# A change to a kernel

A Trainium2 kernel in raw Bass. Each change is traced through the code before it is run; then its result is given, and at the end why.

## The inputs

From the reference program:

~~~python
D_MODEL = 2048
BATCH = 1
SEQ = 512
DEPTH = 1
DEC_BATCH = 8
DEC_SEQ = 8
PAST_LEN = 4096
PAGE_SIZE = 128
HEAD_DIM = 128
N_Q_HEADS = 8
N_KV_HEADS = 2
ATTN_W = N_Q_HEADS * HEAD_DIM
KV_W = N_KV_HEADS * HEAD_DIM
LRU_W = D_MODEL // 2
N_LRU_BLOCKS = 8
LRU_BLOCK = LRU_W // N_LRU_BLOCKS
CONV_W = 4
LRU_C = 8.0
MIX_W = ATTN_W + LRU_W
IN_W = ATTN_W + 2 * KV_W + 2 * LRU_W
D_FF = 4 * D_MODEL
WINDOW = 128
ATTN_BLOCK = WINDOW
N_BUCKETS = 32
MAX_DISTANCE = 128
N_META = 16
EPS = 1e-6
kernel_name = "hymba_griffin_swa_sink_hybrid_step"
_drawn_inputs = setup_inputs
def setup_inputs(seed: int = 0) -> dict:
    key = jax.random.key(seed)
    ks = jax.random.split(key, 32)
    f32 = jnp.float32
    def nrm(k, shape, scale):
        return jax.random.normal(k, shape, f32) * scale
    kv_buf = min(WINDOW, PAST_LEN)
    u = jax.random.uniform(ks[15], (DEPTH, LRU_W), f32, 0.9, 0.999)
    a0 = u ** (1.0 / LRU_C)
    lru_lambda = jnp.log(a0) - jnp.log1p(-a0)
    return {
        "x_prompt": nrm(ks[0], (BATCH, SEQ, D_MODEL), 1.0),
        "x_sample": nrm(ks[1], (DEC_BATCH, DEC_SEQ, D_MODEL), 1.0),
        "cache_k_win": nrm(ks[2], (DEPTH, DEC_BATCH, kv_buf, N_KV_HEADS, HEAD_DIM), 1.0),
        "cache_v_win": nrm(ks[3], (DEPTH, DEC_BATCH, kv_buf, N_KV_HEADS, HEAD_DIM), 1.0),
        "state_conv": nrm(ks[4], (DEPTH, DEC_BATCH, CONV_W - 1, LRU_W), 1.0),
        "state_lru": nrm(ks[5], (DEPTH, DEC_BATCH, LRU_W), 0.5),
        "meta_tokens": nrm(ks[6], (N_META, D_MODEL), 1.0),
        "norm_mix_g": 1.0 + nrm(ks[7], (DEPTH, D_MODEL), 0.02),
        "w_in": nrm(ks[8], (DEPTH, D_MODEL, IN_W), D_MODEL ** -0.5),
        "conv_w": nrm(ks[9], (DEPTH, CONV_W, LRU_W), CONV_W ** -0.5),
        "conv_b": nrm(ks[10], (DEPTH, LRU_W), 0.01),
        "w_gate_a": nrm(ks[11], (DEPTH, N_LRU_BLOCKS, LRU_BLOCK, LRU_BLOCK), LRU_BLOCK ** -0.5),
        "b_gate_a": nrm(ks[12], (DEPTH, LRU_W), 0.01),
        "w_gate_x": nrm(ks[13], (DEPTH, N_LRU_BLOCKS, LRU_BLOCK, LRU_BLOCK), LRU_BLOCK ** -0.5),
        "b_gate_x": nrm(ks[14], (DEPTH, LRU_W), 0.01),
        "lru_lambda": lru_lambda,
        "attn_sinks": nrm(ks[16], (DEPTH, N_Q_HEADS), 1.0),
        "rel_bias": nrm(ks[17], (N_BUCKETS, N_Q_HEADS), 0.5),
        "attn_out_g": 1.0 + nrm(ks[18], (DEPTH, ATTN_W), 0.02),
        "rec_out_g": 1.0 + nrm(ks[19], (DEPTH, LRU_W), 0.02),
        "w_out": nrm(ks[20], (DEPTH, MIX_W, D_MODEL), MIX_W ** -0.5),
        "norm_mlp_g": 1.0 + nrm(ks[21], (DEPTH, D_MODEL), 0.02),
        "w_up": nrm(ks[22], (DEPTH, D_MODEL, D_FF), D_MODEL ** -0.5),
        "w_down": nrm(ks[23], (DEPTH, D_FF, D_MODEL), D_FF ** -0.5),
        "final_norm_g": 1.0 + nrm(ks[24], (D_MODEL,), 0.02),
    }
def setup_inputs(seed=0):
    import zlib
    import numpy as np
    out = dict(_drawn_inputs(seed))
    spreads = {}
    factors = {'b_gate_a': 24.069,
     'b_gate_x': 8.0,
     'attn_sinks': 8.0,
     'attn_out_g': 72.186,
     'rec_out_g': 68.452,
     'norm_mlp_g': 13.315,
     'final_norm_g': 22.616}
    for name, (base, spread) in spreads.items():
        noise = np.random.default_rng([zlib.crc32(name.encode()), seed]).standard_normal(out[name].shape)
        drawn = base * np.exp(spread * noise) if base else spread * noise
        out[name] = __import__('jax').numpy.asarray(drawn.astype(out[name].dtype))
    for name, factor in factors.items():
        out[name] = (out[name] * factor).astype(out[name].dtype)
    return out
~~~

## The kernel

This version passes the check below. Parts that the changes do not touch are left out, as marked.

~~~python
from contextlib import ExitStack
import numpy as np
import concourse.bass as bass
from concourse import mybir
F32 = mybir.dt.float32
F32R = mybir.dt.float32r
ALU = mybir.AluOpType
ACT = mybir.ActivationFunctionType
AX = mybir.AxisListType
P = 128
D_MODEL = 2048
SEQ = 512
META = 16
DEC_B = 8
DEC_T = 8
HEADS = 8
KV = 2
GQ = HEADS // KV
WINDOW = 128
LRU_W = 1024
NB = LRU_W // P
CONV_W = 4
HIST = CONV_W - 1
D_FF = 4 * D_MODEL
BUCKETS = 32
EPS = 1e-6
TP = META + SEQ
TS = DEC_B * DEC_T
T = TP + TS
HALF = T // 2
TA = T - META
HA = TA // 2
KT = D_MODEL // P
BANK = 512
SEQ_S = HIST + DEC_T
CONV_IN = HIST + TP + DEC_B * SEQ_S
LT = CONV_IN - HIST
LH = LT // 2
# ... lines 39 to 44 stand in the diff
SLABS_QKV = (HEADS + 2 * KV) * 2
SLABS_IN = SLABS_REC + SLABS_QKV
SLABS_OUT = KT * 2
S_OUT = SLABS_IN
SLABS = SLABS_IN + SLABS_OUT
G_OUT = 2 * NB + HEADS + 2 * KV
G_MLP = G_OUT + 2 * KT
NORM_X, NORM_ALL = (0, T), (META, TA)
NORM_HALF = [(0, HA), (HA, HA)]
SCALE = 128 ** -0.5
MASKED = -1e30
GY = 384
GYR = 16
GELU_C = float(np.sqrt(2.0 / np.pi))
GELU_K = 0.044715 ** 0.5
_COLS = [("g_mix", KT), ("conv_w", CONV_W * NB), ("conv_b", NB), ("b_a", NB), ("b_x", NB), ("lam", NB),
         ("g_att", HEADS), ("g_rec", NB), ("g_mlp", KT), ("g_fin", KT), ("sink_p", HEADS), ("sink_s", KV),
         ("h0", NB * DEC_B * HIST), ("hist", (NB + 1) * DEC_B * HIST)]
COL = {}
_at = 0
for _n, _w in _COLS:
# ... lines 66 to 71 stand in the diff
UP = D_FF // (2 * P)
DEPTH = KT // 2
DOWN = UP + DEPTH - 1
TILES2 = UP + DOWN
QSLOTS = DEPTH + 1
HW = HA
CW = 4 * HW
def window(v):
    if v < UP:
        return list(range(DEPTH))
    t = v - UP
    return list(range(max(0, t - DEPTH + 1), min(t + 1, UP)))
UP_SLOT = [8, 0, 1, 5, 2, 3, 4, 6]
EARLY = 4
TURN = 4
def quad_at(v, j):
    return UP_SLOT[j] if v < UP else (DEPTH - 1 + j) % QSLOTS
def quad_number(v, j):
    return j if v < UP else DEPTH + j
SUMMED = range(1, DEPTH + 1)
def diffs_before(n):
    return 3 * (n - sum(DEPTH + j < n for j in SUMMED))
FIN_BANKS = [(3, 1), (7, 5)]
X_OPERAND = [0, 1, 2, 5, 4, 3, 6]
SEEDED = [1, 2, 5, 6]
W_FREED = [5, 6, 7, 3]
W_AT = [0]
for _v in range(TILES2):
# ... lines 100 to 105 left out
for _v in range(TILES2):
# ... lines 107 to 109 left out
    elif _t > UP:
# ... lines 111 to 127 left out
        self.eng, self.sem, self.base, self.k = eng, sem, 0, 0
# ... lines 129 to 136 left out
def hymba_layer(nc, weights, x_t, params, consts, rel_bias, onehot, gy_mask, w_gates, cache_kt, cache_v,
# ... lines 138 to 159 left out
    blocks_at = region(6 * SLAB * 4)
    t2_at = region(SLAB * 4)
    pairs_at = region(3 * 2 * SLAB * 4)
# ... lines 163 to 169 left out
    ring_at = blocks_at + 3 * SLAB * 4
    w_raw = sb("w_raw", [RAW, SLAB], F32, ring_at)
    ring_at += RAW * SLAB * 4
    w_hi = [sb(f"w_hi{i}", [SLAB_K, P], F32R, ring_at + SLAB * 4 * o) for i, o in enumerate((2, 1, 5, 6))]
    w_lo = [sb(f"w_lo{i}", [SLAB_K, P], F32R, ring_at + SLAB * 4 * o) for i, o in enumerate((3, 4, 0, 7))]
    par = small("par", [NPAR])
# ... lines 176 to 186 left out
    blk = sb("blk", [6, SLAB], F32, blocks_at)
    w_t2 = sb("w_t2", [SLAB], F32, t2_at)
    w_pair = sb("w_pair", [3, 2, SLAB_K, P], F32R, pairs_at)
# ... lines 190 to 223 left out
    x_raw = sb("x_raw", [KT, T], F32, reg_x)
# ... lines 225 to 234 left out
    hs = sb("hs", [LT], F32, reg_x + 8 * LB)
    kv = sb("kv", [2 * KV, T], F32, reg_x + (KT - 2 * KV) * TILE)
    at = reg_x
    v_tok = sb("v_tok", [6, KV, P], F32, at)
    bias_s = sb("bias_s", [2, KV, P + TS], F32, at + 6144)
    q_s = sb("q_s", [KV, 2 * P], F32, at + 6144 + 3072)
    bias_p = sb("bias_p", [HEADS, 2 * P], F32, at + 6144 + 3072 + 2048)
    assert 19456 + 8192 <= (KT - 2 * KV) * TILE and 9 * LB <= (KT - 2 * KV) * TILE
    rec = sb("rec", [NB, T], F32, reg_h)
    q = sb("q", [HEADS, T], F32, reg_h + NB * TILE)
    ck = sb("ck", [DEC_B, KV, P], F32, reg_a)
    cv = sb("cv", [DEC_B, KV, P], F32, reg_a + 8192)
    probs = [sb("probs0", [GQ, 2 * P], F32, at + 19456), sb("probs1", [GQ, 2 * P], F32, at + 19456 + 4096),
             sb("probs2", [GQ, 2 * P], F32, reg_a + 8 * TILE)]
    probs_t = sb("probs_t", [2, GQ, P], F32, reg_a + 8 * TILE + 4096)
    assert 16384 <= 8 * TILE
    half_out = sb("half_out", [T], F32, stage_at)
    oneh = sb("oneh", [GY], F32, reg_h + NB * TILE)
    relb = sb("relb", [HEADS], F32, reg_h + NB * TILE + 4 * GY)
    gym = sb("gym", [GY], F32, reg_h + NB * TILE + 4 * GY + 32)
    gy = sb("gy", [GY], F32, reg_h + NB * TILE + 8 * GY + 32)
    ps = ctx.enter_context(nc.psum_tensor("ps", [P, 8, BANK], F32))
    def sem(name):
        return ctx.enter_context(nc.semaphore(name))
    raw_landed = [sem(f"raw_landed{i}") for i in range(RAW)]
    x_landed = [sem(f"x_landed{i}") for i in range(8)]
    h_landed = [sem(f"h_landed{i}") for i in range(4)]
    par_landed = sem("par_landed")
# ... lines 263 to 268 stand in the diff
    hi_ready = sem("hi_ready")
    lo_ready = sem("lo_ready")
    slab_used = sem("slab_used")
    group_out = sem("group_out")
    xhi_ready = sem("xhi_ready")
    xlo_ready = sem("xlo_ready")
    rec_lo_ready = sem("rec_lo_ready")
    x_squared = sem("x_squared")
    x_added = sem("x_added")
    sums_ready = sem("sums_ready")
    root_ready = sem("root_ready")
    var_ready = sem("var_ready")
    diag_ready = sem("diag_ready")
    spread_ready = sem("spread_ready")
    sp_atanh = sem("sp_atanh")
    rb_ready = sem("rb_ready")
    gy_ps_ready = sem("gy_ps_ready")
    gy_ready = sem("gy_ready")
    sp_exp = sem("sp_exp")
    sp_ready = sem("sp_ready")
    hist_ready = sem("hist_ready")
    pads_ready = sem("pads_ready")
    tap0_ready = sem("tap0_ready")
    conv_ready = sem("conv_ready")
    xr_kept = sem("xr_kept")
    gates_ready = sem("gates_ready")
    g_squared = sem("g_squared")
    g_poly = sem("g_poly")
# ... lines 297 to 358 left out
    def col(name, i=0, n=1):
        a = COL[name][0]
        return par[:, a + i:a + i + n]
    def dcol(name, i):
        return par[:, bass.ds(i + COL[name][0], 1)]
# ... lines 364 to 395 left out
        return quad_in[:, 0, :, :] if EARLY < n < DEPTH and n % 2 else diff[:, :, :]
    def quad_formed(v):
        if v == UP - 12:
            return DEPTH
        if UP <= v < 2 * UP - 1:
            return DEPTH + v - UP + 1
        return None
    def upper_formed(v):
        if v == UP - 12:
            return DEPTH
        if UP + 2 <= v < 2 * UP - 1:
            return DEPTH + v - UP + 1
        return None
    def diff_formed(v):
        if v == UP - 1:
            return DEPTH + 1
        return None if v == UP else quad_formed(v)
    def blk_wait(eng, v, b):
        eng.wait_ge(blk_landed[(4 * v + b) % 6], 16 * ((4 * v + b) // 6 + 1))
    block = ctx.enter_context(nc.Block())
    @block.sync
    def _(sp):
        def raw_load(i, slot, wait):
            if wait:
                sp.wait_ge(hi_ready, i * RAW + (slot - 1))
                sp.wait_ge(lo_ready, i * RAW + (slot - 1))
            sp.dma_start(w_raw[:, slot, :], weights_v[i, slot]).then_inc(raw_landed[slot], 16)
        weights_v = weights.rearrange("(i j) p n -> i j p n", j=RAW)
# ... lines 424 to 440 stand in the diff
        x_load(7)
        sp.dma_start(gate_w[:, :, :], w_gates[0]).then_inc(gate_landed, 16)
        with sp.Fori(2, SLABS // RAW) as i:
            for j in range(RAW):
                raw_load(i, j, True)
        def w_load(v, b):
            if v >= TILES2:
                return
            g = 4 * v + b
            if g >= 6:
                vo, bo = divmod(g - 6, 4)
                sp.wait_ge(wl_ready, 7 * vo + W_FREED[bo])
            elif g == 3:
                sp.wait_ge(hi_ready, SLABS)
                sp.wait_ge(lo_ready, SLABS)
            elif g == 5:
                sp.wait_ge(slab_used, SLABS)
            n = P * P * len(window(v))
            at = W_AT[v] + b * n
            sp.dma_start(w_block(v, b), w_mlp[at:at + n].rearrange("(p n) -> p n", p=P)).then_inc(blk_landed[g % 6], 16)
        def home_flat(v):
            return home(v).rearrange("p b n -> p (b n)")
        def store_hid(v):
            sp.wait_ge(hid_squared, v + 1)
            sp.dma_start(hid_dram[v], home_flat(v)).then_inc(home_stored[HOME[v]], 16)
        def store_sum(v):
            sp.wait_ge(evac, EV[v + 1])
            sp.dma_start(h_dram[(v - UP) % DEPTH], home_flat(v)).then_inc(home_stored[HOME[v]], 16)
# ... lines 469 to 563 left out
    def _(pe):
        def products(slot, k, buf, kk, first, last, meta=False):
            c0, width = (0, HALF) if meta else (META, HA)
            wh, wl = w_hi[slot][:, k, :], w_lo[slot][:, k, :]
            bank = AHEAD if buf is None else 2 * buf
            for part, (w, lo) in enumerate(((wh, 0), (wh, 1), (wl, 0))):
                for half in range(2):
                    ins = nc.tensor.matmul(ps[:, bank + half, 0:width], w,
                                           act_tile(lo, kk)[:, c0 + half * width:c0 + (half + 1) * width],
                                           start=first and part == 0, stop=last and part == 2)
            return ins
        def slab(s, slot, buf, k0, first, last, ready=None, meta=False):
            pe.wait_ge(hi_ready, s + 1)
            pe.wait_ge(lo_ready, s + 1)
            for k in range(SLAB_K):
                if ready is not None:
                    ready(k)
                ins = products(slot, k, buf, k0 + k, first and k == 0, last and k == SLAB_K - 1, meta)
# ... lines 582 to 590 left out
                                           start=j == 0, stop=j == len(parts) - 1)
            ins.then_inc(sums_ready, 1)
        def spread(n, width=TA, bank=5):
            pe.wait_ge(diag_ready, n + 1)
            for i, c in enumerate(range(0, width, BANK)):
                w = min(BANK, width - c)
                ins = nc.tensor.matmul(ps[:, bank + i, 0:w], ones, diag[:, c:c + w], start=True, stop=True)
            ins.then_inc(spread_ready, 1)
        def spread_half(src, bank):
            nc.tensor.matmul(ps[:, bank, 0:HW], ones, src, start=True, stop=True).then_inc(spread_ready, 1)
        def xready(k):
            pe.wait_ge(xhi_ready, k + 1)
            pe.wait_ge(xlo_ready, k + 1)
        def gates(n):
            pe.wait_ge(conv_ready, n + 1)
            pe.wait_ge(gate_landed, (n + 1) * 16)
            banks = (0, 1, 6, 7) if isinstance(n, int) and n == 0 else (4, 5, 6, 7)
            for gi in range(2):
                for half in range(2):
                    ins = nc.tensor.matmul(ps[:, banks[2 * gi + half], 0:LH], gate_w[:, gi, :],
                                           xc[:, half * LH:(half + 1) * LH], start=True, stop=True)
            ins.then_inc(gates_ready, 1)
        def x_sums():
            pe.wait_ge(con_landed, 16)
            pe.wait_ge(x_added, KT - 1)
            token_sums(acc, cols=NORM_X)
        def x_spread():
            pe.wait_ge(diag_ready, 1)
# ... lines 619 to 625 stand in the diff
                nc.tensor.matmul(ps[0:HEADS, 6, 0:GY], relb[0:BUCKETS, :], oneh[0:BUCKETS, :],
                                 start=True, stop=True).then_inc(gy_ps_ready, 1)
            for b in range(2):
                s = k // SLAB_K * 2 + b
# ... lines 630 to 635 stand in the diff
                    x_spread()
                ins = products(s, k % SLAB_K, b, k, k == 0, k == KT - 1, b == 0)
                if k % SLAB_K == SLAB_K - 1:
                    ins.then_inc(slab_used, 1)
        def gates_within(k):
            if k == SLAB_K - 1:
                gates(0)
        slab(4, 0, None, 0, True, False, ready=gates_within, meta=True)
        slab(5, 1, None, 8, False, True, meta=True)
        group(3, 6, 2, 1)
        gates(1)
        with pe.Fori(2, NB) as n:
            group(n * 2, n * 4, 0, 0, meta=True)
            group(n * 2 + 1, n * 4 + 2, 2, 1)
            gates(n)
        with pe.Fori(0, KV) as j:
            group(j * 2 + 2 * NB, j * 4 + SLABS_REC, 0, 0, meta=True)
            group(j * 2 + 2 * NB + 1, j * 4 + SLABS_REC + 2, 2, 1, meta=True)
        g0, s0 = 2 * NB + 2 * KV, SLABS_REC + 4 * KV
        pe.wait_ge(group_out, g0 - 1)
        slab(s0, 0, 0, 0, True, False)
        pe.wait_ge(rec_added, NB)
        token_sums(acc)
        pe.wait_ge(group_out, 2 * NB + 2 * KV)
        pe.wait_ge(tanh_x, NB)
        for b in range(SEQ // P):
            for g in range(KV):
                i = b * KV + g
# ... lines 664 to 773 left out
        def bank_free(v, i):
# ... lines 775 to 777 left out
            elif v >= UP and i in SEEDED:
                pe.wait_ge(seeded, 4 * (v - UP) + SEEDED.index(i) + 1)
            elif i == 0:
                pe.wait_ge(s1_ready, v)
            elif i == 2:
# ... lines 783 to 842 left out
                ins = nc.tensor.matmul(ps[:, 7, at:at + 1], src[:, c:c + P], ones[:, 0:1], start=opens and t == 0, stop=True,
                                       skip_group_check=True)
            return ins
        pe.wait_ge(fin_squared, 8)
        column_sums(fin_last[:, 0, :], 0, True)
        pe.wait_ge(fin_summed, 1)
        column_sums(fin_sum[:, 0, :], 0)
        column_sums(fin_sum[:, 1, :], 1)
        pe.wait_ge(fin_squared, 9)
        column_sums(fin_last[:, 2, :], 1)
        pe.wait_ge(fin_squared, 10)
        column_sums(fin_last[:, 3, :], 1)
        pe.wait_ge(fin_squared, 11)
        column_sums(fin_last[:, 1, :], 0).then_inc(sums_ready, 1)
        for half in (1, 0):
            pe.wait_ge(diag_ready, 6 - half)
            for bank in FIN_BANKS[half]:
                spread_half(fin_diag[:, half, :], bank)
    @block.scalar
    def _(act):
        def w_high(s, slot, free=True):
            act.wait_ge(raw_landed[slot % RAW], s * 8 + (16 - 8 * (slot % RAW)))
            if free:
                act.wait_ge(slab_used, s - (RING - 1))
            nc.scalar.activation(w_hi[slot][:, :, :], w_raw[:, slot % RAW, :].rearrange("p (k n) -> p k n", k=SLAB_K),
                                 ACT.Copy).then_inc(hi_ready, 1)
        def root(n, blocks=5, at=nrm):
            act.wait_ge(var_ready, n + 1)
# ... lines 871 to 877 stand in the diff
        def square_x(k):
            if k >= 3:
# ... lines 880 to 886 stand in the diff
            if k == KT - 1:
                square_x(k)
# ... lines 889 to 897 stand in the diff
        act.wait_ge(gy_ready, 1)
        act.dma_start(gy_dram.ap(), gy[0:HEADS, :].rearrange("h (o y) -> h o y", o=1).to_broadcast([HEADS, GYR, GY]))\
            .then_inc(gy_stored, 16)
        def tap0(n):
            act.wait_ge(group_out, n * 2 + 1)
            act.wait_ge(hist_ready, n + 1)
            nc.scalar.activation(xc[:, :], xp[:, 0:LT], ACT.Identity, bias=dcol("conv_b", n),
                                 scale=dcol("conv_w", n)).then_inc(tap0_ready, 1)
        def square_rec(n):
            act.wait_ge(rec_ready, n + 1)
            if not isinstance(n, int):
                act.wait_ge(rec_added, n)
            nc.scalar.activation(sq[:, 0, META:T], live_at(rec_f, n), ACT.Square).then_inc(rec_squared, 1)
        def gelu_and_gates(n):
            act.wait_ge(group_out, n * 2 + 2)
            nc.scalar.activation(gel_t[:, :], gel[:, :], ACT.Square, scale=GELU_K).then_inc(g_squared, 1)
            act.wait_ge(g_poly, n + 1)
            nc.scalar.activation(gel_t[:, :], gel_t[:, :], ACT.Tanh, scale=GELU_C).then_inc(g_tanh, 1)
        def gates(n):
            act.wait_ge(gates_ready, n + 1)
            a_ps, x_ps = ps[:, 4:6, 0:LH], ps[:, 6:8, 0:LH]
            if isinstance(n, int):
                act.wait_ge(sp_ready, 1)
                a_ps = ps[:, 0:2, 0:LH]
            nc.scalar.activation(t_a[:, :].rearrange("p (h n) -> p h n", h=2), a_ps, ACT.Tanh,
                                 bias=half_b[:, 0, bass.ds(n, 1)], scale=0.5).then_inc(tanh_a, 1)
            nc.scalar.activation(t_x[:, :].rearrange("p (h n) -> p h n", h=2), x_ps, ACT.Tanh,
                                 bias=half_b[:, 1, bass.ds(n, 1)], scale=0.5).then_inc(tanh_x, 1)
# ... lines 926 to 930 left out
        def rec_block(n):
            def high(i):
                w_high(n * 4 + i, i % RING)
# ... lines 934 to 955 left out
        for i in range(8):
            w_high(SLABS_REC + 4 + i, i % RING)
# ... lines 958 to 972 left out
        nc.scalar.activation(v_tok[:, 1:5, :, :].rearrange("p b g d -> p (b g d)").rearrange("p (c n) -> p c n", c=2),
                             ps[:, 4:6, :], ACT.Copy).then_inc(v_copied, 1)
        nc.scalar.activation(v_tok[0:META, 0, :, :], ps[0:META, 6, 0:KV * P].rearrange("p (g d) -> p g d", g=KV),
                             ACT.Copy).then_inc(v_copied, 1)
        nc.scalar.activation(v_tok[0:TS, 5, :, :], ps[0:TS, 7, 0:KV * P].rearrange("p (g d) -> p g d", g=KV),
                             ACT.Copy).then_inc(v_copied, 1)
# ... lines 979 to 981 left out
        with act.Fori(SLABS_REC // 4 + KV, SLABS_IN // 4 - 1) as j:
            for i in range(4):
                w_high(j * 4 + 4 + i, i)
# ... lines 985 to 1000 left out
        def pt_copy(u):
# ... lines 1002 to 1005 left out
            if kind == "prompt" and i > 0:
                nc.scalar.activation(probs_t[:, :, :, :], ps[:, 0:2, :].rearrange("p c (h n) -> p c h n", h=GQ),
                                     ACT.Copy).then_inc(pt_copied, 1)
            elif kind == "prompt":
                nc.scalar.activation(probs_t[0:META, 0, :, :], ps[0:META, 0, :].rearrange("p (h n) -> p h n", h=GQ),
                                     ACT.Copy).then_inc(act_step, 1)
                nc.scalar.activation(probs_t[:, 1, :, :], ps[:, 1, :].rearrange("p (h n) -> p h n", h=GQ),
                                     ACT.Copy).then_inc(pt_copied, 1)
            else:
                nc.scalar.activation(probs_t[:, 0, 0, :], ps[:, 0, 0:P], ACT.Copy).then_inc(act_step, 1)
                nc.scalar.activation(probs_t[0:TS, 1, 0, :], ps[0:TS, 1, 0:P], ACT.Copy).then_inc(pt_copied, 1)
        def out(u):
            kind, i, g = UNITS[u]
            act.wait_ge(o_ready, u + 1)
            if kind == "prompt":
                nc.scalar.activation(q[:, g * GQ:(g + 1) * GQ, META + i * P:META + (i + 1) * P],
                              ps[:, 2 + u % 2, 0:GQ * P].rearrange("p (h n) -> p h n", h=GQ), ACT.Copy).then_inc(o_copied, 1)
            else:
                c0 = TP + 32 * i
                nc.scalar.activation(q[:, g * GQ:(g + 1) * GQ, c0:c0 + 32].rearrange("p h (b t) -> p b h t", b=4),
                              ps[:, 2 + u % 2, 0:P].rearrange("p (b h t) -> p b h t", b=4, h=GQ), ACT.Copy).then_inc(o_copied, 1)
        w_high(SLABS_IN, 0)
        w_high(SLABS_IN + 1, 1)
        exps(0)
        w_high(SLABS_IN + 2, 2)
        exps(1)
        w_high(SLABS_IN + 3, 3)
# ... lines 1033 to 1035 left out
        for u in range(NU + 1):
            if 2 <= u < NU:
                exps(u)
            if u < NB:
                nc.scalar.activation(act_tile(0, 8 + u)[:, META:T], rec[:, u, META:T], ACT.Copy).then_inc(xhi_ready, 1)
# ... lines 1041 to 1051 left out
        x_v = x_t.rearrange("(k p) t -> p k t", p=P)
        for i in range(4):
            act.dma_start(h_res[:, 4 * i:4 * i + 4, :], x_v[:, 4 * i:4 * i + 4, META:T]).then_inc(h_landed[i], 16)
        act.wait_ge(o_copied, NU)
        for k in range(HEADS):
            nc.scalar.activation(act_tile(0, k)[:, META:T], q[:, k, META:T], ACT.Copy, scale=col("g_att", k)).then_inc(xhi_ready, 1)
# ... lines 1058 to 1071 left out
        def gain_h(n):
# ... lines 1073 to 1075 left out
            nc.scalar.activation(quad_src(n)[:, 0:4:3, :], halves(h_tile(2 * n)), ACT.Copy,
                                 scale=col("g_mlp", 2 * n)).then_inc(u_ready, 1)
            nc.scalar.activation(quad_src(n)[:, 1:3, :], halves(h_tile(2 * n + 1)), ACT.Copy,
                                 scale=col("g_mlp", 2 * n + 1)).then_inc(u_ready, 1)
        def gain_a21(n):
            if n == DEPTH - 1:
                act.wait_ge(diff_ready, 3 * EARLY + 1)
            nc.scalar.activation(part[:, (n - EARLY) % 3, :], h_tile(2 * n)[:, HW:TA], ACT.Copy, scale=col("g_mlp", 2 * n))\
                .then_inc(a21_ready, 1)
        def gain_psum(n):
            act.wait_ge(quad_lo, n)
            act.wait_ge(diff_ready, 3 * n)
            nc.scalar.activation(ps[:, 4, 0:HW], h_tile(2 * n)[:, 0:HW], ACT.Copy, scale=col("g_mlp", 2 * n))\
                .then_inc(u_ready, 1)
            nc.scalar.activation(ps[:, 5:7, 0:HW], halves(h_tile(2 * n + 1)), ACT.Copy, scale=col("g_mlp", 2 * n + 1))\
                .then_inc(u_ready, 1)
        def quad_high(n):
# ... lines 1093 to 1099 left out
            elif n < DEPTH:
# ... lines 1101 to 1107 left out
            else:
# ... lines 1109 to 1111 left out
                elif n <= DEPTH + 2:
# ... lines 1113 to 1115 left out
            if EARLY <= n < DEPTH:
                nc.scalar.activation(quad[:, quad_slot(n), 0, 0, :], h_tile(2 * n)[:, 0:HW], ACT.Copy,
                                     scale=col("g_mlp", 2 * n))
                nc.scalar.activation(quad[:, quad_slot(n), 0, 1:3, :], halves(h_tile(2 * n + 1)), ACT.Copy,
                                     scale=col("g_mlp", 2 * n + 1)).then_inc(quad_hi, 1)
                return
            nc.scalar.activation(quad[:, quad_slot(n), 0, 0:3, :], quad_src(n)[:, 0:3, :], ACT.Copy).then_inc(quad_hi, 1)
        def diff_high(n):
# ... lines 1124 to 1127 left out
            nc.scalar.activation(quad[:, quad_slot(n), 0, 3:7, :], diff_buf(n), ACT.Copy).then_inc(diff_hi, 1)
        def w_round(v, i):
# ... lines 1130 to 1140 left out
            nc.scalar.activation(w_half(v, i, 0), w_operand(v, i), ACT.Copy).then_inc(wh_ready, 1)
        def seed(v, i):
# ... lines 1143 to 1149 left out
            nc.scalar.activation(ps[:, i, 0:HW], home(v)[:, {1: 0, 2: 3, 5: 2, 6: 1}[i], :], ACT.Copy,
                                 scale=1.0 if i in (1, 2) else -1.0).then_inc(seeded, 1)
        def unit(v):
# ... lines 1153 to 1157 left out
            nc.scalar.activation(part[:, 0, :], ps[:, 0, 0:HW], ACT.Copy).then_inc(s1_ready, 1)
# ... lines 1159 to 1173 left out
            nc.scalar.activation(part[:, 1, :], ps[:, 2, 0:HW], ACT.Copy).then_inc(p4_ready, 1)
# ... lines 1175 to 1194 left out
        for b in range(3):
            w_high(S_OUT + 4 + b, b)
        square_h(0, 0)
        w_high(S_OUT + 7, 3)
# ... lines 1199 to 1203 left out
        with act.Fori(1, KT // 2 - TURN // 2) as j:
            for b in range(2):
                w_high(j * 4 + S_OUT + 4 + 2 * b, 2 * b)
                w_high(j * 4 + S_OUT + 5 + 2 * b, 2 * b + 1)
# ... lines 1208 to 1211 left out
        for i in range(SLABS_OUT - TURN, SLABS_OUT):
            w_high(S_OUT + i, i % RING)
# ... lines 1214 to 1252 left out
        def gain_fin(f):
# ... lines 1254 to 1256 left out
            nc.scalar.activation(home(v)[:, 0:4:3, :], home(v)[:, 0:4:3, :], ACT.Copy, scale=col("g_fin", 2 * p))\
                .then_inc(fin_scaled, 1)
            nc.scalar.activation(home(v)[:, 1:3, :], home(v)[:, 1:3, :], ACT.Copy, scale=col("g_fin", 2 * p + 1))\
                .then_inc(fin_scaled, 1)
        for v in range(TILES2):
            unit(v)
        gain_fin(4)
        gain_fin(5)
        v = TILES2 - 1
        for b, at in ((0, 1), (2, 5), (3, 6), (1, 7)):
            act.wait_ge(evac, EV[v] + at)
            nc.scalar.activation(fin_last[:, b, :], home(v)[:, b, :], ACT.Square).then_inc(fin_squared, 1)
        root(4, 6, nrm_b)
        gain_fin(6)
        for half in (1, 0):
            act.wait_ge(spread_ready, 9 - 2 * half)
            nc.scalar.activation(fin_rb[:, half, :], ps[:, FIN_BANKS[half][1], 0:HW], ACT.Copy).then_inc(fin_rb_ready, 1)
    @block.gpsimd
    def _(pool):
        step = Steps(pool, pool_step)
        def w_low(s, slot, free=True):
            pool.wait_ge(raw_landed[slot % RAW], s * 8 + (16 - 8 * (slot % RAW)))
            pool.wait_ge(hi_ready, s + 1)
            if free:
                pool.wait_ge(slab_used, s - (RING - 1))
            nc.gpsimd.tensor_tensor(w_lo[slot][:, :, :], w_raw[:, slot % RAW, :].rearrange("p (k n) -> p k n", k=SLAB_K),
                                    w_hi[slot][:, :, :].bitcast(F32), ALU.subtract).then_inc(lo_ready, 1)
        g = nc.gpsimd
        def history(n):
            a = COL["hist"][0]
# ... lines 1287 to 1293 stand in the diff
        a = COL["hist"][0]
        nc.gpsimd.tensor_copy(sample(xp, S0)[:, :, 0:HIST],
                              par[:, a:a + DEC_B * HIST].rearrange("p (b t) -> p b t", b=DEC_B)).then_inc(hist_ready, 1)
        w_low(4, 0)
        w_low(5, 1)
        pool.wait_ge(sp_atanh, 1)
        for d in (15, 13, 11, 9, 7, 5, 3, 1):
            step(g.tensor_tensor(spt[:, 0, :], spt[:, 0, :], spt[:, 3, :], ALU.mult))
            step(g.tensor_scalar(spt[:, 0, :], spt[:, 0, :], 1.0 / d, None, ALU.add))
        step(g.tensor_tensor(spt[:, 0, :], spt[:, 0, :], spt[:, 1, :], ALU.mult))
        step(g.tensor_scalar(spt[:, 0, :], spt[:, 0, :], 4.0, None, ALU.mult))
        g.tensor_tensor(sp2[:, :], spt[:, 0, :], spt[:, 2, :], ALU.add).then_inc(sp_ready, 1)
        def kept(n):
            pool.wait_ge(conv_ready, n + 1)
            nc.gpsimd.tensor_copy(conv_f[:, bass.ds(n * 9 * HIST, HIST)], xp[:, TP:TP + HIST]).then_inc(pool_step, 1)
            nc.gpsimd.tensor_copy(conv_f[:, bass.ds(n * 9 * HIST + HIST, DEC_B * HIST)].rearrange("p (b t) -> p b t", b=DEC_B),
                                  sample(xp, S0)[:, :, DEC_T:SEQ_S]).then_inc(xr_kept, 1)
            pool.wait_ge(xr_kept, n + 1)
        def add_rec(n, first):
            pool.wait_ge(rec_squared, n + 1)
            if first:
                pool.wait_ge(sums_ready, 1)
                nc.gpsimd.tensor_copy(acc[:, META:T], sq[:, 0, META:T]).then_inc(rec_added, 1)
            else:
                pool.wait_ge(rec_added, n)
                nc.gpsimd.tensor_tensor(acc[:, META:T], acc[:, META:T], sq[:, 0, META:T], ALU.add).then_inc(rec_added, 1)
        def rec_block(n, first):
            if not first:
# ... lines 1322 to 1348 left out
        for u in range(NU):
            if u < NB:
                pool.wait_ge(xhi_ready, KT + u + 1)
                nc.gpsimd.tensor_tensor(act_tile(1, 8 + u)[:, META:T], rec[:, u, META:T], act_tile(0, 8 + u)[:, META:T].bitcast(F32),
                                        ALU.subtract).then_inc(rec_lo_ready, 1)
# ... lines 1354 to 1399 left out
    def _(dve):
# ... lines 1401 to 1428 left out
            v.tensor_copy(dst[:, c0:c0 + w], ps[:, bank, 0:w]).then_inc(rb_ready, 1)
            dve.wait_ge(rb_ready, n + 1)
        def rsqrt(n, features, dst, cols=NORM_ALL):
            diagonals(n, features, cols)
            spread_out(n, dst, cols)
        dve.wait_ge(par_landed, 16)
        step(v.tensor_scalar(spt[:, 2, :], col("lam", 0, NB), -1.0, None, ALU.mult))
        v.tensor_tensor(spt[:, 0, :], col("lam", 0, NB), spt[:, 2, :], ALU.min).then_inc(sp_exp, 1)
        v.tensor_scalar(half_b[:, 0, :], col("b_a", 0, NB), 0.5, None, ALU.mult).then_inc(dve_step, 1)
        v.tensor_scalar(half_b[:, 1, :], col("b_x", 0, NB), 0.5, None, ALU.mult).then_inc(dve_step, 1)
        step.k += 2
        dve.wait_ge(sp_exp, 2)
        step(v.tensor_scalar(spt[:, 3, :], spt[:, 1, :], 2.0, None, ALU.add))
        step(v.reciprocal(spt[:, 3, :], spt[:, 3, :]))
        step(v.memset(spt[:, 0, :], 1.0 / 17.0))
        step(v.tensor_scalar(spt[:, 2, :], spt[:, 2, :], 0.0, 2.0, ALU.max, ALU.mult))
        step(v.tensor_tensor(spt[:, 1, :], spt[:, 1, :], spt[:, 3, :], ALU.mult))
        v.tensor_tensor(spt[:, 3, :], spt[:, 1, :], spt[:, 1, :], ALU.mult).then_inc(sp_atanh, 1)
        def slab_low(s):
            dve.wait_ge(hi_ready, s + 1)
            v.tensor_tensor(w_lo[s][:, :, :], w_raw[:, s % RAW, :].rearrange("p (k n) -> p k n", k=SLAB_K),
                            w_hi[s][:, :, :].bitcast(F32), ALU.subtract).then_inc(lo_ready, 1)
        def x_low(k):
            dve.wait_ge(xhi_ready, k + 1)
            v.scalar_tensor_tensor(act_tile(1, k)[:, :], x_raw[:, k, :], col("g_mix", k), act_tile(0, k)[:, :].bitcast(F32),
                                   ALU.mult, ALU.subtract).then_inc(xlo_ready, 1)
        def add_x(k):
            dve.wait_ge(x_squared, k + 1)
# ... lines 1457 to 1466 stand in the diff
                x_low(k)
# ... lines 1468 to 1473 stand in the diff
        dve.wait_ge(spread_ready, 1)
        step(v.tensor_copy(rb[:, BANK:T], ps[:, 6, GY:GY + T - BANK]))
        v.tensor_copy(rb[:, 0:BANK], ps[:, 7, 0:BANK]).then_inc(rb_ready, 1)
        dve.wait_ge(rb_ready, 1)
        STEPS_REC = 18
        first_base = step.k
        def rec_block(n):
            step.loop(n * STEPS_REC + first_base)
            dve.wait_ge(slab_used, n * 4 + 2)
            dve.wait_ge(hist_ready, n + 1)
            b = AHEAD if isinstance(n, int) and n == 1 else 0
            v.tensor_tensor(xp[:, HIST:HIST + HALF], ps[:, b, 0:HALF], rb[:, 0:HALF], ALU.mult).then_inc(dve_step, 1)
            v.tensor_tensor(xp[:, HIST + HALF:HIST + TP], ps[:, b + 1, 0:TP - HALF], rb[:, HALF:TP], ALU.mult)\
                .then_inc(dve_step, 1)
            step.k += 2
            v.tensor_tensor(sample(xp, S0)[:, :, HIST:SEQ_S],
                            ps[:, b + 1, TP - HALF:HALF].rearrange("p (b t) -> p b t", b=DEC_B),
                            rb[:, TP:T].rearrange("p (b t) -> p b t", b=DEC_B), ALU.mult).then_inc(group_out, 1)
            dve.wait_ge(group_out, n * 2 + 1)
            dve.wait_ge(tap0_ready, n + 1)
            for j in range(1, CONV_W):
                ins = v.scalar_tensor_tensor(xc[:, :], xp[:, j:j + LT], dcol("conv_w", n + j * NB), xc[:, :],
                                             ALU.mult, ALU.add)
                if j < CONV_W - 1:
                    step(ins)
            ins.then_inc(conv_ready, 1)
            dve.wait_ge(slab_used, n * 4 + 4)
            v.tensor_tensor(halves(gel[:, :]), acc_pair(1), live(rb), ALU.mult).then_inc(group_out, 1)
# ... lines 1502 to 1517 left out
            step(v.tensor_copy(pads[1], par[:, bass.ds(n * (DEC_B * HIST) + COL["h0"][0], DEC_B * HIST)].rearrange(
# ... lines 1519 to 1560 left out
        def front(u):
# ... lines 1562 to 1583 left out
            v.tensor_tensor(st[:, 2, hs_], sink, st[:, 0, hs_], ALU.subtract).then_inc(negmax_ready, 1)
# ... lines 1585 to 1607 left out
        for k in range(HEADS):
            dve.wait_ge(xhi_ready, KT + NB + k + 1)
            v.scalar_tensor_tensor(act_tile(1, k)[:, META:T], q[:, k, META:T], col("g_att", k), act_tile(0, k)[:, META:T].bitcast(F32),
                                   ALU.mult, ALU.subtract).then_inc(xlo_ready, 1)
# ... lines 1612 to 1627 left out
        def quad_diff(n):
# ... lines 1629 to 1638 left out
            v.tensor_tensor(d[:, 0:2, :], a1122, a21.to_broadcast([P, 2, HW]), ALU.subtract).then_inc(diff_ready, 1)
            dve.wait_ge(diff_ready, diffs_before(n) + 1)
            v.scalar_tensor_tensor(d[:, 2, :], d[:, 1, :], -1.0, a11, ALU.mult, ALU.subtract).then_inc(diff_ready, 1)
            dve.wait_ge(diff_ready, diffs_before(n) + 2)
            v.scalar_tensor_tensor(d[:, 3, :], a12, -1.0, d[:, 2, :], ALU.mult, ALU.subtract).then_inc(diff_ready, 1)
        def quad_low(n):
            dve.wait_ge(quad_hi, n + 1)
            x = ps[:, 4:7, 0:HW] if EARLY <= n < DEPTH else quad_src(n)[:, 0:3, :]
            v.tensor_tensor(quad[:, quad_slot(n), 1, 0:3, :], x, quad[:, quad_slot(n), 0, 0:3, :].bitcast(F32), ALU.subtract)\
                .then_inc(quad_lo, 1)
        def diff_low(n):
            dve.wait_ge(diff_hi, n + 1)
            v.tensor_tensor(quad[:, quad_slot(n), 1, 3:7, :], diff_buf(n),
                            quad[:, quad_slot(n), 0, 3:7, :].bitcast(F32), ALU.subtract).then_inc(diff_lo, 1)
        def w_rest(u, i):
# ... lines 1654 to 1656 left out
            v.tensor_tensor(w_half(u, i, 1), w_operand(u, i), w_half(u, i, 0).bitcast(F32), ALU.subtract).then_inc(wl_ready, 1)
# ... lines 1658 to 1673 left out
        def hid_sums(j):
# ... lines 1675 to 1681 left out
            v.tensor_tensor(diff[:, 0:2, :], c[:, 0:3:2, :], c[:, 3:4, :].to_broadcast([P, 2, HW]), ALU.subtract)\
                .then_inc(s_summed, 1)
            dve.wait_ge(s_summed, 3 * k + 1)
            v.scalar_tensor_tensor(diff[:, 2, :], diff[:, 1, :], -1.0, c[:, 0, :], ALU.mult, ALU.subtract).then_inc(s_summed, 1)
            dve.wait_ge(s_summed, 3 * k + 2)
            v.scalar_tensor_tensor(diff[:, 3, :], c[:, 1, :], -1.0, diff[:, 2, :], ALU.mult, ALU.subtract).then_inc(s_summed, 1)
# ... lines 1688 to 1698 left out
        def unit(u):
# ... lines 1700 to 1731 left out
            v.scalar_tensor_tensor(part[:, 3, :], bank[4], -1.0, part[:, 2, :], ALU.mult, ALU.subtract).then_inc(evac, 1)
            dve.wait_ge(p4_ready, u + 1)
            v.tensor_tensor(c[:, 3, :], part[:, 1, :], bank[4], ALU.subtract).then_inc(evac, 1)
# ... lines 1735 to 1743 left out
            v.tensor_tensor(c[:, 2, :], part[:, 3, :], bank[5], ALU.subtract).then_inc(evac, 1)
            w_sum(u + 1, 1)
            w_rest(u + 1, 1)
            if EVACS[u] == 7:
                dve.wait_ge(evac, EV[u] + 5)
                v.tensor_tensor(c[:, 3, :], c[:, 3, :], c[:, 2, :], ALU.subtract).then_inc(evac, 1)
# ... lines 1750 to 1752 left out
            v.tensor_tensor(c[:, 1, :], part[:, 3, :], bank[6], ALU.subtract).then_inc(evac, 1)
# ... lines 1754 to 1878 left out
_IN = ["weights", "x_t", "params", "consts", "rel_bias", "onehot", "gy_mask", "w_gates", "cache_kt", "cache_v",
# ... lines 1880 to 1882 left out
def kernel(x_prompt, x_sample, cache_k_win, cache_v_win, state_conv, state_lru, meta_tokens, norm_mix_g, w_in, conv_w,
# ... lines 1884 to 1892 left out
    def slab_rows(t, ks, m):
        return t[ks, m].transpose(1, 0, 2).reshape(1, P, SLAB)
# ... lines 1895 to 1930 left out
    parts = {"g_mix": per_channel(norm_mix_g), "conv_w": per_channel(A(conv_w)[0]), "conv_b": per_channel(conv_b),
             "b_a": per_channel(b_gate_a), "b_x": per_channel(b_gate_x), "lam": per_channel(lru_lambda),
             "g_att": per_channel(attn_out_g), "g_rec": per_channel(rec_out_g), "g_mlp": per_channel(norm_mlp_g),
             "g_fin": per_channel(A(final_norm_g)[None]), "sink_p": np.broadcast_to(sinks, (P, HEADS)),
             "sink_s": sink_s, "h0": h0.reshape(P, -1), "hist": hist.reshape(P, -1)}
    params = c(np.concatenate([parts[n] for n, _ in _COLS], axis=1))
# ... lines 1937 to 1947 left out
    arrays = {
        "weights": weights, "x_t": x_t, "params": params, "consts": consts, "rel_bias": c(A(rel_bias)),
# ... lines 1950 to 1976 left out
~~~

## The check

Each version is built for the chip and then run in the instruction-level simulator with its race detector on. The run must end, and the outputs must be finite and agree with the reference within bounds. A version can fail by a data race, a semaphore race, a deadlock, NaN or inf, wrong values, a read of memory that it has not written, or a refusal by the build. The simulator fills memory that was never written with NaN and refuses most reads of bytes that still belong to an earlier tile.

## Change 1, to the kernel above

~~~diff
--- before.py
+++ after.py
@@ -39,6 +39,7 @@
 S0 = TP + HIST
 SLAB_K = 8
 SLAB = SLAB_K * P
+HEAD_K = SLAB_K // 2
 RING = 4
 RAW = 2
 SLABS_REC = 2 * NB * 2
@@ -66,6 +67,7 @@
     COL[_n] = (_at, _w)
     _at += _w
 NPAR = _at
+PAR_HEAD = COL["g_att"][0]
 UNITS = [("prompt", i, g) for g in range(KV) for i in range(SEQ // P)] + [("sample", i, g) for g in range(KV) for i in range(2)]
 NU = len(UNITS)
 NU_PROMPT = SEQ // P * KV
@@ -263,6 +265,9 @@
     con_landed = sem("con_landed")
     rel_landed = sem("rel_landed")
     gate_landed = sem("gate_landed")
+    head_landed = [sem("head_landed0"), sem("head_landed1")]
+    head_hi = sem("head_hi")
+    head_lo = sem("head_lo")
     cache_landed = sem("cache_landed")
     gy_stored = sem("gy_stored")
     bias_landed = sem("bias_landed")
@@ -424,17 +429,23 @@
         x_v = x_t.rearrange("(k p) t -> p k t", p=P)
         def x_load(i):
             sp.dma_start(x_raw[:, 2 * i:2 * i + 2, :], x_v[:, 2 * i:2 * i + 2, :]).then_inc(x_landed[i], 16)
-        sp.dma_start(par[:, :], params).then_inc(par_landed, 16)
-        raw_load(0, 0, False)
-        x_load(0)
+        sp.dma_start(par[:, 0:PAR_HEAD], params[:, 0:PAR_HEAD]).then_inc(par_landed, 16)
+        sp.dma_start(w_raw[:, 0, 0:HEAD_K * P], weights_v[0, 0, :, 0:HEAD_K * P]).then_inc(head_landed[0], 16)
+        sp.dma_start(x_raw[:, 0:1, :], x_v[:, 0:1, :]).then_inc(head_landed[1], 16)
+        sp.dma_start(x_raw[:, 1:2, :], x_v[:, 1:2, :]).then_inc(x_landed[0], 16)
         raw_load(0, 1, False)
-        for i in range(1, 5):
+        x_load(1)
+        sp.dma_start(w_raw[:, 0, HEAD_K * P:SLAB], weights_v[0, 0, :, HEAD_K * P:SLAB]).then_inc(raw_landed[0], 16)
+        for i in range(2, 5):
             x_load(i)
+        sp.dma_start(par[:, PAR_HEAD:NPAR], params[:, PAR_HEAD:NPAR]).then_inc(par_landed, 16)
         sp.dma_start(con[:, :, :], consts).then_inc(con_landed, 16)
         sp.dma_start(oneh[0:BUCKETS, :], onehot).then_inc(rel_landed, 16)
         sp.dma_start(relb[0:BUCKETS, :], rel_bias).then_inc(rel_landed, 16)
         sp.dma_start(gym[0:HEADS, :], gy_mask).then_inc(rel_landed, 16)
-        raw_load(1, 0, True)
+        sp.wait_ge(hi_ready, 2)
+        sp.wait_ge(lo_ready, 2)
+        raw_load(1, 0, False)
         x_load(5)
         raw_load(1, 1, True)
         x_load(6)
@@ -619,7 +630,16 @@
             nc.tensor.matmul(ps[:, 7, 0:BANK], ones, diag[:, 0:BANK], start=True, stop=True)
             pe.wait_ge(gy_ready, 1)
             nc.tensor.matmul(ps[:, 6, GY:GY + T - BANK], ones, diag[:, BANK:T], start=True, stop=True).then_inc(spread_ready, 1)
-        for k in range(KT):
+        pe.wait_ge(head_hi, 1)
+        pe.wait_ge(head_lo, 1)
+        for k in range(2):
+            xready(k)
+            products(0, k, 0, k, k == 0, False, True)
+        pe.wait_ge(hi_ready, 1)
+        pe.wait_ge(lo_ready, 1)
+        for k in range(2):
+            products(1, k, 1, k, k == 0, False)
+        for k in range(2, KT):
             xready(k)
             if k == KT - 6:
                 pe.wait_ge(rel_landed, 48)
@@ -630,6 +650,9 @@
                 if k % SLAB_K == 0:
                     pe.wait_ge(hi_ready, s + 1)
                     pe.wait_ge(lo_ready, s + 1)
+                if k == HEAD_K and b == 0:
+                    pe.wait_ge(hi_ready, 2)
+                    pe.wait_ge(lo_ready, 2)
                 if k == KT - 3 and b == 1:
                     x_sums()
                 if k == KT - 1 and b == 1:
@@ -871,7 +894,9 @@
             nc.scalar.activation(at[:, 0, 0:blocks], at[:, 1, 0:blocks], ACT.Sqrt).then_inc(root_ready, 1)
         act.wait_ge(sp_exp, 1)
         nc.scalar.activation(spt[:, 1, :], spt[:, 0, :], ACT.Exp).then_inc(sp_exp, 1)
-        w_high(0, 0, False)
+        act.wait_ge(head_landed[0], 16)
+        nc.scalar.activation(w_hi[0][:, 0:HEAD_K, :], w_raw[:, 0, 0:HEAD_K * P].rearrange("p (k n) -> p k n", k=HEAD_K),
+                             ACT.Copy).then_inc(head_hi, 1)
         def x_high(k):
             nc.scalar.activation(act_tile(0, k)[:, :], x_raw[:, k, :], ACT.Copy, scale=col("g_mix", k))\
                 .then_inc(xhi_ready, 1)
@@ -880,7 +905,9 @@
                 act.wait_ge(x_added, k - 2)
             nc.scalar.activation(acc[:, :] if k == 0 else sq[:, k % 2, :], x_raw[:, k, :], ACT.Square).then_inc(x_squared, 1)
         for k in range(KT):
-            if k % 2 == 0:
+            if k == 0:
+                act.wait_ge(head_landed[1], 16)
+            elif k % 2 == 0 or k == 1:
                 act.wait_ge(x_landed[k // 2], 16)
             if k in (6, 8):
                 w_high(k // 2 - 1, k // 2 - 1, False)
@@ -889,9 +916,17 @@
                 x_high(k)
                 continue
             x_high(k)
-            if k == 0:
+            if k == 1:
+                square_x(0)
                 w_high(1, 1, False)
-            square_x(k)
+            if k == 3:
+                act.wait_ge(raw_landed[0], 16)
+                nc.scalar.activation(w_hi[0][:, HEAD_K:, :],
+                                     w_raw[:, 0, HEAD_K * P:SLAB].rearrange("p (k n) -> p k n", k=HEAD_K),
+                                     ACT.Copy).then_inc(hi_ready, 1)
+            if k > 0:
+                square_x(k)
+        act.wait_ge(par_landed, 32)
         w_high(4, 0)
         root(0)
         w_high(5, 1)
@@ -1287,7 +1322,7 @@
             nc.gpsimd.tensor_copy(sample(xp, S0)[:, :, 0:HIST],
                                   par[:, bass.ds(n * (DEC_B * HIST) + a, DEC_B * HIST)].rearrange(
                                       "p (b t) -> p b t", b=DEC_B)).then_inc(hist_ready, 1)
-        pool.wait_ge(par_landed, 16)
+        pool.wait_ge(par_landed, 32)
         pool.wait_ge(x_squared, 2)
         pool.wait_ge(xlo_ready, 2)
         step(nc.gpsimd.memset(xp[:, 0:HIST], 0.0))
@@ -1457,10 +1492,20 @@
             if k >= 2:
                 dve.wait_ge(x_added, k - 1)
             v.tensor_tensor(acc[:, :], acc[:, :], sq[:, k % 2, :], ALU.add).then_inc(x_added, 1)
-        slab_low(0)
+        dve.wait_ge(head_hi, 1)
+        v.tensor_tensor(w_lo[0][:, 0:HEAD_K, :], w_raw[:, 0, 0:HEAD_K * P].rearrange("p (k n) -> p k n", k=HEAD_K),
+                        w_hi[0][:, 0:HEAD_K, :].bitcast(F32), ALU.subtract).then_inc(head_lo, 1)
         x_low(0)
-        slab_low(1)
-        for k in range(1, KT):
+        x_low(1)
+        dve.wait_ge(hi_ready, 1)
+        v.tensor_tensor(w_lo[1][:, :, :], w_raw[:, 1, :].rearrange("p (k n) -> p k n", k=SLAB_K),
+                        w_hi[1][:, :, :].bitcast(F32), ALU.subtract).then_inc(lo_ready, 1)
+        add_x(1)
+        for k in range(2, KT):
+            if k == 4:
+                dve.wait_ge(hi_ready, 2)
+                v.tensor_tensor(w_lo[0][:, HEAD_K:, :], w_raw[:, 0, HEAD_K * P:SLAB].rearrange("p (k n) -> p k n", k=HEAD_K),
+                                w_hi[0][:, HEAD_K:, :].bitcast(F32), ALU.subtract).then_inc(lo_ready, 1)
             if k in (7, 8):
                 slab_low(k - 5)
             if k < KT - 1:
@@ -1468,6 +1513,7 @@
                 add_x(k)
         add_x(KT - 1)
         x_low(KT - 1)
+        dve.wait_ge(par_landed, 32)
         diagonals(0, D_MODEL, NORM_X)
         dve.wait_ge(gy_ps_ready, 1)
         v.tensor_tensor(gy[0:HEADS, :], ps[0:HEADS, 6, 0:GY], gym[0:HEADS, :], ALU.add).then_inc(gy_ready, 1)
~~~

### Trace

1. The hunks, in order.
- Constants: `HEAD_K = 4`. `PAR_HEAD = COL["g_att"][0]` splits `par` before `g_att`.
- New semaphores: `head_landed[0..1]`, `head_hi`, `head_lo`.
- SP queue: `par` is loaded in two DMAs, both on `par_landed`. Slab 0 is loaded in two halves, on `head_landed[0]` and `raw_landed[0]`. `x_raw` tiles 0 and 1 come separately, on `head_landed[1]` and `x_landed[0]`. `raw_load(1, 0)` has explicit waits of 2.
- PE: k = 0, 1 are peeled, slab 0 first and then slab 1. An added wait of 2 stands at k = 4, b = 0.
- ACT: the high part of slab 0 is made in halves (`head_hi`, then `hi_ready`). `square_x(0)` moves, and a wait `par_landed` 32 is added.
- Pool: `par_landed` 16 becomes 32.
- DVE: `w_lo[0]` is made in halves (`head_lo`, then `lo_ready`), the first x operations are reordered, and a wait `par_landed` 32 is added.

2. Columns of `par`. The head holds g_mix, conv_w, conv_b, b_a, b_x and lam; the tail starts at g_att and ends with hist. Early readers on DVE are `col("lam", ...)`, `b_a`, `b_x`, `g_mix`, all in the head. ACT reads `g_mix` after `sp_exp`, which follows DVE's `par_landed` wait. The pool reads `hist` after 32. By columns, every early read is in the head.

3. Slab 0 bytes. The first DMA writes `w_raw[:, 0, 0:512]`, the second 512:1024. ACT reads the lower half after `head_landed[0]` 16 and the upper half after `raw_landed[0]` 16. Do two DMAs share `raw_landed[0]` in flight? The tail DMA is the first incrementer. The next, `raw_load(1, 0, False)`, comes after `hi_ready` 2 and `lo_ready` 2, and `hi_ready` 2 is ACT's upper half, which itself waited for `raw_landed[0]` 16. The full count was therefore consumed before the second DMA issues. Closed.

4. Order of `hi_ready` and `lo_ready`. ACT at k = 1 does x_high(1), square_x(0), then `w_high(1, 1, False)`, which waits `raw_landed[1]` for 1*8 + 8 = 16, and gives `hi_ready` = 1. At k = 3 the upper half of slab 0 gives 2. DVE: slab 1 low after `hi_ready` 1 gives `lo_ready` 1; at k = 4 slab 0 upper after `hi_ready` 2 gives 2. Slabs 2 and 3 then give 3 and 4, as `slab_low(2)` waits for 3. The counts return to the original ones from slab 2 on.

5. Overwrite of `w_raw` slot 0 by slab 2. The readers are ACT head, ACT upper, DVE head and DVE upper. The waits 2 and 2 cover the last of each engine. ScalarE and VectorE queues are strict FIFO by the Trainium skill's PSUM page, so the heads finished earlier. Slot 1 (`raw_load(1, 1, True)`) waits 1*2 + 0 = 2 on both, and slab 1 was done at 1. Closed.

6. PE. The peeled trips call `products(0, k, 0, k, k == 0, False, True)` and `products(1, k, 1, k, k == 0, False)`. The loop's form has meta = (b == 0), slot s = b for k < 8, first at k == 0. The arguments match, banks 0, 1 and 2, 3. k = 0..3 of slab 0 need only the head. At k = 4 the wait is 2/2 for the upper half. Slab 1 was guarded by 1/1. At k = 8, s = 2, the waits are 3. `slab_used` is incremented at k = 7 and 15 only, untouched by the peeling.

7. Could the start hang? ACT: head_hi; x_high(0) after `head_landed[1]`; k = 1 after `x_landed[0]`; square_x(0), slab 1, square_x(1) with no wait; k = 2; k = 3: upper half, then square_x(3) waits `x_added` 1. DVE: head_lo, x_low(0), x_low(1), slab 1 low, add_x(1) waits `x_squared` 2, which ACT gives at k = 1. Then k = 2 and 3 need `x_squared` 3 and 4, and k = 4 needs `hi_ready` 2, all earlier on ACT. ACT at k = 6 needs `raw_landed[0]` 2*8 + 16 = 32, from `raw_load(1, 0)`, issued after `lo_ready` 2. That is DVE at k = 4, which needs nothing from ACT at k = 6. x tiles to k = 9 are issued before that SP wait. No cycle.

8. `acc` and `sq`. square_x(0) writes `acc`; add_x(1) reads it after `x_squared` 2. square_x(3) reuses `sq[1]` after `x_added` 1, and square_x(4) reuses `sq[0]` after 2. Closed.

9. `par_landed`. The first increment comes from `sp.dma_start(par[:, 0:PAR_HEAD], ...).then_inc(par_landed, 16)`, the second from `sp.dma_start(par[:, PAR_HEAD:NPAR], ...).then_inc(par_landed, 16)`. DVE has `dve.wait_ge(par_landed, 16)` before it reads `lam`. Is anything placed between the two DMAs that makes the first complete? Between them on SP stand only further `dma_start` calls, `raw_load(0, 1, False)` without a wait, and `x_load` calls; the first SP wait, `sp.wait_ge(hi_ready, 2)`, comes after the second `par` DMA. So both may be in flight together. The Trainium skill's DMA page says completion is not FIFO per issuing engine and that with two DMAs in flight on one semaphore a wait for the first 16 can be filled by the later one's early engine increments. The wait for 16 can thus be met by either DMA or by a mix, while part of `lam` or `g_mix` has not landed.

10. The waits of 32 (ACT, pool, DVE) take the sum of both and are sound. `rel_landed` has three DMAs but is waited at 48, the full total. `head_landed` and `x_landed[0]` have one DMA each. Only the wait for 16 is ambiguous.

11. Weighing. Counts, slots, banks and progress all close. The remaining fault is that the 16 on `par_landed` can be met by different increments, the definition of a semaphore race. It is met at DVE's first instruction. The data would often be right by timing, as seven or more DMAs stand between, but a detector that goes by ordering should report it. The forecast is a semaphore race on `par_landed`; the doubt is whether the detector treats DMAs of one queue as ordered.

Verdict before the run: it fails with a semaphore race (chance of passing: 27 in 100).

### Result

The version failed with a semaphore race.

~~~text
SemaphoreRace: SP (I-135) increments semaphore 114:par_landed from 16 to 32 and is not ordered after DVE (I-19569)'s wait for it >= 16, which can be met by SP (I-125) (incremented it to 16) and also by this update: on hardware the wait may pass after either.
~~~

## Trying a fix

Step 9 found this fault: I-125 and I-135 are the two `par` loads on SP, I-19569 is DVE's wait for 16, and semaphore 114 is `par_landed`. The tail load needs its own semaphore, and the three waits for 32 must move to it.

~~~diff
--- before.py
+++ after.py
@@ -267,4 +267,5 @@
     gate_landed = sem("gate_landed")
     head_landed = [sem("head_landed0"), sem("head_landed1")]
+    par_tail_landed = sem("par_tail_landed")
     head_hi = sem("head_hi")
     head_lo = sem("head_lo")
@@ -439,5 +440,5 @@
         for i in range(2, 5):
             x_load(i)
-        sp.dma_start(par[:, PAR_HEAD:NPAR], params[:, PAR_HEAD:NPAR]).then_inc(par_landed, 16)
+        sp.dma_start(par[:, PAR_HEAD:NPAR], params[:, PAR_HEAD:NPAR]).then_inc(par_tail_landed, 16)
         sp.dma_start(con[:, :, :], consts).then_inc(con_landed, 16)
         sp.dma_start(oneh[0:BUCKETS, :], onehot).then_inc(rel_landed, 16)
@@ -927,5 +928,5 @@
             if k > 0:
                 square_x(k)
-        act.wait_ge(par_landed, 32)
+        act.wait_ge(par_tail_landed, 16)
         w_high(4, 0)
         root(0)
@@ -1323,5 +1324,5 @@
                                   par[:, bass.ds(n * (DEC_B * HIST) + a, DEC_B * HIST)].rearrange(
                                       "p (b t) -> p b t", b=DEC_B)).then_inc(hist_ready, 1)
-        pool.wait_ge(par_landed, 32)
+        pool.wait_ge(par_tail_landed, 16)
         pool.wait_ge(x_squared, 2)
         pool.wait_ge(xlo_ready, 2)
@@ -1514,5 +1515,5 @@
         add_x(KT - 1)
         x_low(KT - 1)
-        dve.wait_ge(par_landed, 32)
+        dve.wait_ge(par_tail_landed, 16)
         diagonals(0, D_MODEL, NORM_X)
         dve.wait_ge(gy_ps_ready, 1)
~~~

Each `par` semaphore now has one DMA and one full count, so no other update can meet either wait. ACT and the pool get the head's arrival in order through `sp_exp` and `x_squared`, both behind DVE's wait. The patch takes one more semaphore, and left-out lines may hold a reader or a wait that was missed. The orders of slab 0, `lo_ready` and `x_added` recount cleanly, so a pass is likely. Chance of passing: 88 in 100.

The patched version passed the check.

The patched version passed; it was not run on a chip. The patch cures the fault, and gives up one semaphore and no part of the change. The text before the patch says "The tail load needs its own semaphore", which is too strong: raising DVE's first wait to 32 would also close the race, but would hold DVE's start until the tail lands. No run tested the three moved waits one by one.

## Why change 1 failed

An update that a wait did not count, and by which that wait can also be met, must be ordered after the wait, or after the updates that the wait counted. The tail load's update of `par_landed` is ordered after neither DVE's wait for 16 nor the head load's update. The message names the missing order after the wait, and the Trainium skill's DMA page gives the reason why two loads in flight can fill one count. Before the change one DMA loaded all of `par`, so the count of 16 had one source.

A chip could be harmed: DVE could read `lam`, `b_a`, `b_x` or `g_mix` before all partitions land, though the nine DMAs issued between probably make that rare (inferred, not run on a chip).

The trace in hindsight. The forecast before the run was right, and step 9 decided it. Step 10 rightly cleared the waits for 32; the patched version moves exactly those three to `par_tail_landed`. The result settles the doubt in step 11 for this case: the checker does not treat the increments of these two DMAs of one queue as ordered. Step 3 rightly separated the safe case, `raw_landed[0]`, whose next DMA is behind `hi_ready` 2.

To carry over. When one load is split into two DMAs that keep one semaphore, check every remaining wait for the first 16: unless the issuer waits between them for something that follows that wait, or for the full completion of the first DMA, give the second DMA its own semaphore or wait for the full total everywhere.
